# A change to a kernel

A Trainium2 kernel in raw Bass. Each change is traced through the code before it is run; then its result is given, and at the end why.

## The inputs

From the reference program:

~~~python
D_MODEL = 1024
BATCH = 1
SEQ = 1024
DEPTH = 1
DEC_BATCH = 8
DEC_SEQ = 4
PAST_LEN = 256
PAGE_SIZE = 128
N_META = 16
ATT_WIDTH = D_MODEL // 2
POOL_WIDTH = D_MODEL - ATT_WIDTH
N_ATT_HEADS = 4
HEAD_DIM = ATT_WIDTH // N_ATT_HEADS
QK_DIM = HEAD_DIM // 2
ROPE_DIM = QK_DIM // 4
ROPE_THETA = 500000.0
POOL_WINDOWS = (2, 4, 8, 16)
N_POOL_GROUPS = len(POOL_WINDOWS)
POOL_GROUP_DIM = POOL_WIDTH // N_POOL_GROUPS
POOL_STATE = max(POOL_WINDOWS) - 1
IN_WIDTH = 3 * ATT_WIDTH + POOL_WIDTH
N_KEYS = 128
N_EXPERTS = N_KEYS * N_KEYS
PEER_HEADS = 8
PEER_QDIM = 256
PEER_HALF = PEER_QDIM // 2
PEER_TOPK = 16
PEER_BLOCK = 128
Q_BLOCK = 128
EPS = 1e-6
NEG = -1e30
kernel_name = 'hymba_diffattn_pool_peer_step'
_drawn_inputs = setup_inputs
def setup_inputs(seed: int = 0) -> dict:
    key = jax.random.key(seed)
    ks = jax.random.split(key, 26)
    f32 = jnp.float32
    n_pages = PAST_LEN // PAGE_SIZE
    n_pool = (DEC_BATCH * n_pages * 5) // 4
    nrm = lambda k, s, sc: jax.random.normal(k, s, f32) * sc
    gain = lambda k, s: 1.0 + 0.05 * jax.random.normal(k, s, f32)
    perm = jax.random.permutation(ks[5], n_pool)[:DEC_BATCH * n_pages]
    return {
        'x_prompt': nrm(ks[0], (BATCH, SEQ, D_MODEL), 1.0),
        'x_sample': nrm(ks[1], (DEC_BATCH, DEC_SEQ, D_MODEL), 1.0),
        'cache_k': nrm(ks[2], (DEPTH, n_pool, PAGE_SIZE, N_ATT_HEADS, 2 * QK_DIM), 1.0),
        'cache_v': nrm(ks[3], (DEPTH, n_pool, PAGE_SIZE, N_ATT_HEADS, HEAD_DIM), 1.0),
        'state_pool': nrm(ks[4], (DEPTH, DEC_BATCH, POOL_STATE, POOL_WIDTH), 1.0),
        'page_table': perm.reshape(DEC_BATCH, n_pages).astype(jnp.int32),
        'meta_tokens': nrm(ks[6], (N_META, D_MODEL), 1.0),
        'norm1_g': gain(ks[7], (DEPTH, D_MODEL)),
        'w_in': nrm(ks[8], (DEPTH, D_MODEL, IN_WIDTH), D_MODEL ** -0.5),
        'q_norm_g': gain(ks[9], (DEPTH, QK_DIM)),
        'k_norm_g': gain(ks[10], (DEPTH, QK_DIM)),
        'lambda_q1': nrm(ks[11], (DEPTH, QK_DIM), 0.1),
        'lambda_k1': nrm(ks[12], (DEPTH, QK_DIM), 0.1),
        'lambda_q2': nrm(ks[13], (DEPTH, QK_DIM), 0.1),
        'lambda_k2': nrm(ks[14], (DEPTH, QK_DIM), 0.1),
        'subln_g': gain(ks[15], (DEPTH, HEAD_DIM)),
        'w_pool': nrm(ks[16], (DEPTH, N_POOL_GROUPS, POOL_GROUP_DIM, POOL_GROUP_DIM), POOL_GROUP_DIM ** -0.5),
        'b_pool': nrm(ks[17], (DEPTH, N_POOL_GROUPS, POOL_GROUP_DIM), 0.02),
        'pool_scale': gain(ks[18], (DEPTH, POOL_WIDTH)),
        'w_out': nrm(ks[19], (DEPTH, D_MODEL, D_MODEL), D_MODEL ** -0.5),
        'norm2_g': gain(ks[20], (DEPTH, D_MODEL)),
        'w_query': nrm(ks[21], (DEPTH, D_MODEL, PEER_HEADS * PEER_QDIM), D_MODEL ** -0.5),
        'sub_keys': nrm(ks[22], (DEPTH, PEER_HEADS, 2, N_KEYS, PEER_HALF), PEER_HALF ** -0.5),
        'w_u': nrm(ks[23], (DEPTH, N_EXPERTS, D_MODEL), D_MODEL ** -0.5),
        'w_v': nrm(ks[24], (DEPTH, N_EXPERTS, D_MODEL), 0.3),
    }
def setup_inputs(seed=0):
    import zlib
    import numpy as np
    out = dict(_drawn_inputs(seed))
    spreads = {}
    factors = {'b_pool': 3.407}
    for name, (base, spread) in spreads.items():
        noise = np.random.default_rng([zlib.crc32(name.encode()), seed]).standard_normal(out[name].shape)
        drawn = base * np.exp(spread * noise) if base else spread * noise
        out[name] = __import__('jax').numpy.asarray(drawn.astype(out[name].dtype))
    for name, factor in factors.items():
        out[name] = (out[name] * factor).astype(out[name].dtype)
    return out
~~~

## The kernel

This version passes the check below. Parts that the changes do not touch are left out, as marked.

~~~python
import math
from contextlib import ExitStack
import concourse.bass as bass
from concourse import mybir
import numpy as np
F32 = mybir.dt.float32
BF16 = mybir.dt.bfloat16
I32 = mybir.dt.int32
U32 = mybir.dt.uint32
ALU = mybir.AluOpType
ACT = mybir.ActivationFunctionType
AX = mybir.AxisListType
P = 128
D = 1024
DC = D // P
ATT = 512
HEADS = 4
QK = 64
ROPE = QK // 4
HALF = ROPE // 2
INW = 3 * ATT + 512
META = 16
SEQ = 1024
SEQS = 8
NEW = 4
PAST = 256
PAGE = 128
PAGES = PAST // PAGE
TILES = 9
LAST = TILES - 1
TAIL = META + SEQ - LAST * P
ROWS8 = TAIL + SEQS * NEW
KEYS = LAST * P
KTW = KEYS + ROWS8
WINDOWS = (2, 4, 8, 16)
STATE = 15
PH = 8
NK = 128
TOPK = 16
GROUPS = 2 * PH
PICKS = PH * TOPK
NEXP = NK * NK
EPS = 1e-6
NEG = -1e30
LAM_INIT = 0.8 - 0.6 * math.exp(-0.3 * 0)
SLOTS = 5
GRP = 4
SW = PAST + ROWS8
FOLD = 64
ROWSF = FOLD + ROWS8
TOPU = 10
_SHORT = -PICKS % SLOTS
_LONG = (PICKS - _SHORT * (SLOTS - 1)) // SLOTS
SLOT = [s for i in range(_LONG + _SHORT) for s in range(SLOTS - 1 if 10 <= i < 10 + _SHORT else SLOTS)]
USE = [SLOT[:k + 1].count(SLOT[k]) for k in range(PICKS)]
KVBUF = 3
EARLY = 1
def keys_of(t):
    return min(t + 1, LAST) * P
def blocks_of(t):
    return keys_of(t) // P
class Plan:
# ... lines 63 to 74 left out
    gate = top + tops
    promote = gate + 1
    sample0, samplew = project + 6, 20
    sample_out = sample0 + samplew * SEQS // GRP
    residual, x1n_free = 16, 24
    @classmethod
    def head(cls, k, at, h):
        return [i for i, a in enumerate(at) if k == cls.head0 + cls.headw * h + a]
    @classmethod
    def choice(cls, k):
        return [divmod(i, TOPU) for i in range(4 * TOPU) if k == cls.top + i * cls.tops // (4 * TOPU)]
class Counter:
    def __init__(self, eng):
        self.eng, self.count = eng, {}
    def __call__(self, sem, more=1):
        self.count[sem] = self.count.get(sem, 0) + more
        return self.count[sem]
    def settle(self):
        for sem, n in self.count.items():
            self.eng.sem_inc(sem, -n)
        self.count = {}
def build(nc, x, xT, g1T, w_in, gqk, cs, mt, mst, state, w_pool, b_poolT, scaleT, wqT, skT, g2T, g2b, lams,
          rows01, w_out, subT, mask, mext, msam, ktc, vc, pages, wuv, iota,
          y_all, k_all, v_all, p_last, state_old):
    with ExitStack() as ctx:
        def sb(name, n, dt=F32):
            return ctx.enter_context(nc.sbuf_tensor(name, [P, n], dt))
        def pb(name, n):
            return ctx.enter_context(nc.psum_tensor(name, [P, n], F32))
        def sem(name):
            return ctx.enter_context(nc.semaphore(name))
        sam_dram = nc.dram_tensor("sam_dram", [P, ATT], F32).ap()
        qp_dram = nc.dram_tensor("qp_dram", [TILES, P, 1024], F32).ap()
        big1 = sb("big1", 16384)
        big2 = sb("big2", 16384)
        KT = sb("KT", HEADS * KTW)
        V = sb("V", TILES * ATT)
# ... lines 112 to 120 left out
        fold_id = sb("fold_id", ROWS8)
        diag = sb("diag", SLOTS * P)
        idx_n = sb("idx_n", PICKS, I32)
        idx_c = sb("idx_c", PICKS, I32)
        gate_n = sb("gate_n", PICKS)
        gate_c = sb("gate_c", PICKS)
        dots = sb("dots", SLOTS)
        gel = sb("gel", SLOTS)
        amp = sb("amp", SLOTS)
        iota16 = sb("iota16", TOPK)
        sm = sb("sm", P)
# ... lines 132 to 134 left out
        w_out_sb = big1[:, 0:8192].rearrange("p (c n) -> p c n", c=DC)
        ring = [big1[:, 8192 + 2048 * i:8192 + 2048 * (i + 1)] for i in range(4)] + [slot5[:, :]]
        att = maskw
        w_route = big2[:, :].rearrange("p (c n) -> p c n", c=DC)
        KT3 = KT[:, :].rearrange("p (h n) -> p h n", h=HEADS)
        V3 = V[:, :].rearrange("p (t n) -> p t n", t=TILES)
        def part(lo, n):
            return big2[:, lo:lo + n]
# ... lines 143 to 173 left out
        QZ = diag[:, 0:P * (1 + HEADS)]
        AZ = ring[4][:, 0:P * (1 + 3 * HEADS)]
        PT = ring[4][:, P * (1 + 3 * HEADS):2 * D].rearrange("p (k n) -> p k n", k=3)
# ... lines 177 to 182 left out
        def col(i, n=1):
            return sm[:, i:i + n]
# ... lines 185 to 197 left out
        Y = pb("Y", 1024)
        S0 = pb("S0", 1024)
        S1 = pb("S1", 1024)
        T = pb("T", 512)
        O = pb("O", 512)
        S = [S0, S1]
# ... lines 204 to 209 left out
        pe_own, act_own, dve_own, pool_own = sem("pe_own"), sem("act_own"), sem("dve_own"), sem("pool_own")
# ... lines 211 to 270 left out
        kv_free = sem("kv_free")
        kv_in = [sem(f"kv_in{i}") for i in range(KVBUF)]
        sam_in = sem("sam_in")
        sam_min, sam_exp, sam_a = sem("sam_min"), sem("sam_exp"), sem("sam_a")
        sam_store, sam_kept = sem("sam_store"), sem("sam_kept")
        add_free, add_in = sem("add_free"), sem("add_in")
        qz_ready, qz_free = sem("qz_ready"), sem("qz_free")
        pt_ready = sem("pt_ready")
        idx_lo, idx_hi = sem("idx_lo"), sem("idx_hi")
        slot_free = [sem(f"slot_free{s}") for s in range(SLOTS)]
        landed = [sem(f"landed{s}") for s in range(SLOTS)]
        dot_ready = sem("dot_ready")
        diag_ready = sem("diag_ready")
        y_ready = sem("y_ready")
        y_free = sem("y_free")
        y_store = sem("y_store")
        y_stored = sem("y_stored")
        x1n_read = sem("x1n_read")
        gate_ready = sem("gate_ready")
        block = ctx.enter_context(nc.Block())
        def exp_of(c, t):
            return e_first[c] if t == 0 else [e0, e1][c][:, 0:keys_of(t)]
        def bank_of(c, t):
            return S0[:, 512 * c:512 * c + P] if t == 0 else S[c][:, 0:keys_of(t)]
        def tile_rows(t):
            return P if not isinstance(t, int) or t < LAST else ROWS8
        @block.sync
        def _(sp):
            n = Counter(sp)
            def head_load(t, par):
                sp.wait_ge(in_free, n(in_free))
                sp.dma_start(hxT[par], xT[t]).then_inc(xT_in[par], 16)
                sp.dma_start(hx[par], x[t]).then_inc(x_in[par], 16)
                sp.dma_start(hcs[par], cs[t]).then_inc(cs_in[par], 16)
                sp.dma_start(hmt[par], mt[t]).then_inc(mt_in[par], 16)
            def head_store(t, par):
                r = tile_rows(t)
                sp.wait_ge(k_store, n(k_store))
                sp.dma_start(k_all[t][0:r, :], hqk[par][0:r, 512:1024]).then_inc(stored, 16)
                sp.wait_ge(v_store, n(v_store))
                sp.dma_start(v_all[t][0:r, :], V3[0:r, t, :]).then_inc(stored, 16)
                if r < P:
                    sp.dma_start(p_last, hp[par][0:r, :]).then_inc(stored, 16)
                sp.wait_ge(qp_store, n(qp_store, 2))
                sp.dma_start(qp_dram[t], hqp[par]).then_inc(stored, 16)
                sp.wait_ge(stored, n(stored, 64 if r < P else 48))
                sp.sem_inc(qk_free, 1)
            sp.dma_start(hg1, g1T).then_inc(c_pool, 16)
            head_load(0, 0)
            for c in range(DC):
                sp.dma_start(w_in_sb[:, :, c, :], w_in[c].rearrange("p (q n) -> p q n", q=4)).then_inc(c_w_in[c], 16)
                if c == 3:
# ... lines 323 to 325 left out
                    sp.dma_start(g2c, g2T).then_inc(c_dve, 16)
                    sp.dma_start(subc, subT).then_inc(c_dve, 16)
                    sp.dma_start(r01, rows01).then_inc(c_dve, 16)
                    sp.dma_start(emask[:, :], mext).then_inc(c_dve, 16)
                    sp.dma_start(att[:, 0:256], lams).then_inc(c_dve, 16)
                    sp.dma_start(g2w[:, :], g2b).then_inc(c_dve, 16)
                    sp.dma_start(iota16[:, :], iota).then_inc(c_dve, 16)
            sp.dma_start(hwp, w_pool).then_inc(c_pe, 16)
            sp.dma_start(hst[0:SEQS * STATE, :], state).then_inc(c_pe, 16)
            sp.dma_start(hmst[0:SEQS * STATE, :], mst).then_inc(c_pe, 16)
            sp.dma_start(skT_sb, skT).then_inc(c_pe, 16)
            sp.dma_start(pt[0:1, :], pages).then_inc(c_sp, 16)
            sp.dma_start(state_old, state.rearrange("(b j) n -> b j n", b=SEQS)[:, NEW:STATE, :]).then_inc(stored, 16)
            sp.wait_ge(stored, n(stored, 16))
# ... lines 340 to 353 left out
            def a_load(t):
                sp.wait_ge(a_over, n(a_over))
                sp.dma_start(mask_sb, mask[t]).then_inc(mask_in, 16)
                sp.dma_start(qpw[:, :], qp_dram[t]).then_inc(qp_in, 16)
            def x_load(t):
                sp.wait_ge(x1n_free, n(x1n_free))
                sp.dma_start(x1n, x[t]).then_inc(x1_in, 16)
            def sample_load():
                for g in range(SEQS // GRP):
                    sp.dma_start(msam_sb[g], msam[g]).then_inc(sam_in, 16)
                sp.dma_start(sam_q.rearrange("p h n -> p (h n)"), qp_dram[LAST][:, 0:512]).then_inc(sam_in, 16)
                for i in range(2 * SEQS):
# ... lines 366 to 377 left out
            def y_out(t):
                r = tile_rows(t)
                sp.wait_ge(y_store, n(y_store))
                sp.dma_start(y_all[t][0:r, :], (aT if r == P else e0)[0:r, :]).then_inc(stored, 16)
                sp.wait_ge(stored, n(stored, 16))
                sp.sem_inc(y_stored, 1)
            a_load(0)
            x_load(0)
            sp.wait_ge(folded, n(folded))
            sp.dma_start(w_out_sb, w_out.rearrange("(c p) n -> p c n", p=P)).then_inc(wo_in, 16)
            sp.wait_ge(folded, n(folded))
            sample_load()
            a_load(1)
            n.settle()
            with sp.Fori(0, LAST - 1) as t:
                x_load(t + 1)
                a_load(t + 2)
                y_out(t)
                n.settle()
            x_load(LAST)
            sp.wait_ge(add_free, n(add_free))
# ... lines 399 to 402 left out
        def _(pool):
            n = Counter(pool)
            pool.memset(ident[:, :], 0.0).then_inc(pool_own, 1)
            pool.memset(hp[1], 0.0).then_inc(p0_ready, 1)
            pool.wait_ge(pool_own, n(pool_own))
            pool.affine_select(out=ident[:, :], in_=ident[:, :], compare_op=ALU.not_equal, fill=1.0,
                               base=0, pattern=[[-1, P]], channel_multiplier=1).then_inc(pool_own, 1)
            pool.wait_ge(pool_own, n(pool_own))
            pool.memset(fold_id[:, :], 0.0).then_inc(pool_own, 1)
            pool.wait_ge(pool_own, n(pool_own))
            for base in (0, -FOLD):
                pool.affine_select(out=fold_id[:, :], in_=fold_id[:, :], compare_op=ALU.not_equal, fill=1.0,
                                   base=base, pattern=[[-1, ROWS8]], channel_multiplier=1).then_inc(pool_own, 1)
                pool.wait_ge(pool_own, n(pool_own))
            pool.sem_inc(ident_pe, 1)
            pool.sem_inc(ident_act, 1)
            pool.wait_ge(c_pool, n(c_pool, 16))
            n.settle()
            def head(par):
                pool.wait_ge(xT_in[par], n(xT_in[par], 16))
                v = hxT[par].rearrange("p (c n) -> p c n", c=DC)
                pool.tensor_tensor(v, v, hg1.unsqueeze(2).to_broadcast([P, DC, P]), ALU.mult).then_inc(pool_own, 1)
                pool.wait_ge(pool_own, n(pool_own))
                pool.sem_inc(xg_ready, 1)
            with pool.Fori(0, LAST // 2):
                head(0)
                head(1)
                n.settle()
            head(0)
            pool.sem_inc(head_over, 1)
            n.settle()
            def gather(r, steps):
                for k in range(steps):
                    if k == 0:
                        pool.wait_ge(idx_lo, n(idx_lo))
                    if k == PICKS // 2:
                        pool.wait_ge(idx_hi, n(idx_hi))
                    pool.wait_ge(slot_free[SLOT[k]], n(slot_free[SLOT[k]]))
                    pool.indirect_dma_start(ring[SLOT[k]][0:r, :], None, wuv,
                                            bass.IndirectOffsetOnAxis(ap=idx_c[0:r, k:k + 1], axis=0)
                                            ).then_inc(landed[SLOT[k]], 16)
                n.settle()
            with pool.Fori(0, LAST):
                gather(P, PICKS)
            gather(ROWSF, PICKS // 2)
        @block.tensor
        def _(pe):
            n = Counter(pe)
            def head(par, first=False, last=False):
                pe.wait_ge(xg_ready, n(xg_ready))
                if first:
                    pe.wait_ge(z_free, n(z_free, 4))
                    for c in range(DC):
                        pe.wait_ge(c_w_in[c], n(c_w_in[c], 16))
                        for q in range(4):
                            mm = pe.matmul(zbank[q], hxT[par][:, c * P:(c + 1) * P], w_in_sb[:, q, c, :],
                                           start=(c == 0), stop=(c == DC - 1), skip_group_check=True)
                            if c == DC - 1:
                                mm.then_inc(z_ready, 1)
                else:
                    for q in range(4):
                        pe.wait_ge(z_free, n(z_free))
# ... lines 465 to 484 left out
                for g in range(4):
                    s = slice(g * P, (g + 1) * P)
                    pe.matmul(dTp[:, s], hp[par][:, s], hmt[par][:, s], start=True, stop=False)
                    mm = pe.matmul(dTp[:, s], hp[1 - par][:, s], hmt[par][:, 512 + g * P:512 + (g + 1) * P],
                                   start=False, stop=not last)
# ... lines 490 to 509 left out
            def fold(j):
                if j % 4 == 0:
                    pe.wait_ge(wq_in[j // 4], n(wq_in[j // 4], 16))
                pe.wait_ge(fold_free, n(fold_free))
                for c in range(DC):
                    mm = pe.matmul(fold_bank[j % 2][:, c * P:(c + 1) * P], wqT_sb[:, j, c * P:(c + 1) * P],
                                   skT_sb[:, j, :], start=True, stop=True)
                mm.then_inc(fold_ready, 1)
# ... lines 518 to 588 left out
            def sample_flip():
                pe.wait_ge(sam_a, n(sam_a))
                pe.wait_ge(t_free, n(t_free))
                pe.transpose(T[:, 0:P], Ps[:, 0:P], ident[:, :])
                pe.transpose(T[:, P:2 * P], Ps[:, P:2 * P], ident[:, :])
                pe.transpose(T[0:ROWS8, 2 * P:3 * P], Ps[:, 2 * P:SW], ident[:, :]).then_inc(t_ready, 1)
# ... lines 595 to 610 left out
            def flip_att():
                pe.wait_ge(att_ready, n(att_ready))
                pe.wait_ge(t_free, n(t_free))
                for h in range(HEADS):
                    mm = pe.transpose(T[:, h * P:(h + 1) * P], att[:, h * P:(h + 1) * P], ident[:, :])
                mm.then_inc(t_ready, 1)
            def project(u):
                c, m = divmod(u, 2)
                if u == 0:
                    pe.wait_ge(t_evac, n(t_evac))
                    pe.wait_ge(s_free, n(s_free))
                lhs = aT[:, c * P:(c + 1) * P] if c < HEADS else pyT[:, c - HEADS, :]
                mm = pe.matmul(S0[:, m * 512:(m + 1) * 512], lhs, w_out_sb[:, c, m * 512:(m + 1) * 512],
                               start=(c == 0), stop=(c == DC - 1), skip_group_check=True)
                if u == 2 * DC - 1:
                    mm.then_inc(proj_ready, 1)
            def flip_x1(m):
                if m == 0:
                    pe.wait_ge(x1_ready, n(x1_ready))
                pe.wait_ge(t_free, n(t_free))
                for i in range(4):
                    b = 4 * m + i
                    mm = pe.transpose(T[:, i * P:(i + 1) * P], x1n[:, b * P:(b + 1) * P], ident[:, :])
                mm.then_inc(t_ready, 1)
            def route(u):
                q, c = divmod(u, DC)
                if u == 0:
                    pe.wait_ge(t_evac, n(t_evac, 2))
                    pe.wait_ge(s_free, n(s_free))
                mm = pe.matmul(route_bank[q], aT[:, c * P:(c + 1) * P], w_route[:, c, q * 512:(q + 1) * 512],
                               start=(c == 0), stop=(c == DC - 1), skip_group_check=True)
                if c == DC - 1:
                    mm.then_inc(route_ready, 1)
            def a_part(k, t):
                at = Plan
                for h in range(HEADS):
                    for u in at.head(k, at.scores, h):
                        scores_of(h, u, t)
                    for m in at.head(k, at.flip, h):
                        flip(m, t)
                    for u in at.head(k, at.values, h):
                        values(h, u, t)
                if t == 0 and k == at.project:
                    pe.wait_ge(wo_ready, n(wo_ready))
                if t == 0 and k == at.route:
                    pe.wait_ge(route_w, n(route_w))
                if t == 0:
                    for g in range(SEQS // GRP):
                        s = at.sample0 + at.samplew * g
                        for i in range(GRP):
                            if k == s + 2 * i + 1:
                                sample_scores(GRP * g + i)
                            if k == s + 12 + 2 * i + 1:
                                sample_values(GRP * g + i)
                        if k == s + 10:
                            sample_flip()
                if k == at.flip_att:
                    flip_att()
                if at.project <= k < at.project + 2 * DC:
                    project(k - at.project)
                for m in range(2):
                    if k == at.flip_x1[m]:
                        flip_x1(m)
                if at.route <= k < at.route + 4 * DC:
                    route(k - at.route)
            def g_step(k, r, steps):
                s = SLOT[k]
                w = P if r == P else ROWS8
                if k == 0:
                    pe.wait_ge(y_free, n(y_free))
                pe.wait_ge(diag_ready, n(diag_ready))
                for m in range(2):
                    mm = pe.matmul(Y[0:w, m * 512:(m + 1) * 512], diag[0:r, s * P:s * P + w],
                                   ring[s][0:r, D + m * 512:D + (m + 1) * 512],
                                   start=(k == 0), stop=(k == steps - 1), skip_group_check=True)
                mm.then_inc(slot_free[s] if k < steps - 1 else y_ready, 1)
                if k == Plan.residual:
                    for m in range(2):
                        mm = pe.matmul(Y[0:w, m * 512:(m + 1) * 512], ident[:, 0:w], x1n[:, m * 512:(m + 1) * 512],
                                       start=False, stop=False, skip_group_check=True)
                    mm.then_inc(x1n_read, 1)
            for j in range(GROUPS):
                fold(j)
                for k in range(3 * j, 3 * j + 3):
                    a_part(k, 0)
            for k in range(3 * GROUPS, PICKS):
                a_part(k, 0)
            for t in range(LAST):
                for k in range(PICKS):
                    g_step(k, P, PICKS)
                    a_part(k, t + 1)
            for k in range(PICKS // 2):
                g_step(k, ROWSF, PICKS // 2)
        @block.scalar
        def _(act):
            n = Counter(act)
            act.sem_inc(z_free, 4)
            act.sem_inc(qTp_free, 1)
            act.sem_inc(t_free, 1)
            act.sem_inc(o_free, 1)
            act.wait_ge(eps_ready, n(eps_ready))
            n.settle()
            def head(par, t):
                act.wait_ge(x_in[par], n(x_in[par], 16))
# ... lines 715 to 740 left out
                act.activation(hdT, dTp, ACT.Copy).then_inc(dT_ready, 1)
            with act.Fori(0, LAST // 2) as j:
                head(0, 2 * j)
                head(1, 2 * j + 1)
# ... lines 745 to 752 left out
            def exps(c, t):
                last = t == LAST
                act.wait_ge(nm_ready, n(nm_ready))
                e = exp_of(c, t)
                act.activation(e, e, ACT.Exp, scale=-1.0, bias=nm[:, c:c + 1],
                               accum_out=sums[:, c:c + 1]).then_inc(act_own, 1)
                if last:
                    act.activation([ex0, ex1][c], [ex0, ex1][c], ACT.Exp, scale=-1.0, bias=nm[:, c:c + 1],
                                   accum_out=sums[:, 2 + c:3 + c]).then_inc(act_own, 1)
                act.wait_ge(act_own, n(act_own, 2 if last else 1))
                if c == 1:
                    act.sem_inc(exp_ready, 1)
            def evac(dst, src):
                act.wait_ge(t_ready, n(t_ready))
                act.activation(dst, src, ACT.Copy).then_inc(act_own, 1)
                act.wait_ge(act_own, n(act_own))
                act.sem_inc(t_free, 1)
                act.sem_inc(t_evac, 1)
# ... lines 771 to 823 left out
                        act.activation(work[:, q * 512:(q + 1) * 512], route_bank[q], ACT.Copy, scale=r2)\
                            .then_inc(act_own, 1)
                        act.wait_ge(act_own, n(act_own))
                        act.sem_inc(sc_ready, 1)
                        if q == 3:
                            act.sem_inc(s_free, 1)
                if k == at.gate + 1:
                    act.wait_ge(gexp_in, n(gexp_in))
                    act.activation(gate_n[:, :], gate_n[:, :], ACT.Exp).then_inc(gexp_out, 1)
            def g_step(k, r):
                s = SLOT[k]
                w = P if r == P else ROWS8
                act.wait_ge(dot_ready, n(dot_ready))
                act.activation(gel[0:r, s:s + 1], dots[0:r, s:s + 1], ACT.Gelu).then_inc(act_own, 1)
                act.wait_ge(act_own, n(act_own))
                if k == 0:
                    act.wait_ge(gate_ready, n(gate_ready))
                    act.activation(gate_c[:, :], gate_n[:, :], ACT.Copy).then_inc(act_own, 1)
                    act.wait_ge(act_own, n(act_own))
                    if r < P:
                        act.activation(gate_c[FOLD:ROWSF, 0:PICKS // 2], gate_n[0:ROWS8, PICKS // 2:], ACT.Copy)\
                            .then_inc(act_own, 1)
                        act.wait_ge(act_own, n(act_own))
                act.activation(amp[0:r, s:s + 1], gel[0:r, s:s + 1], ACT.Copy, scale=gate_c[0:r, k:k + 1])\
                    .then_inc(act_own, 1)
                act.wait_ge(act_own, n(act_own))
                act.activation(diag[0:r, s * P:s * P + w], (ident if r == P else fold_id)[0:r, 0:w], ACT.Copy,
                               scale=amp[0:r, s:s + 1]).then_inc(diag_ready, 1)
            for k in range(PICKS):
                a_part(k, 0)
            for t in range(LAST):
                for k in range(PICKS):
                    g_step(k, P)
                    a_part(k, t + 1)
            for k in range(PICKS // 2):
                g_step(k, ROWSF)
        @block.vector
        def _(dve):
            n = Counter(dve)
            dve.memset(eps, EPS).then_inc(dve_own, 1)
            dve.wait_ge(dve_own, n(dve_own))
            dve.sem_inc(eps_ready, 1)
            dve.sem_inc(in_free, 2)
            dve.sem_inc(qk_free, 2)
            dve.sem_inc(kTp_free, 1)
            dve.sem_inc(py_free, 1)
            dve.sem_inc(s_free, 1)
            dve.sem_inc(kv_free, KVBUF)
            dve.sem_inc(y_stored, 1)
            dve.sem_inc(slot_free[0], 1)
            dve.sem_inc(slot_free[1], 1)
            dve.sem_inc(x1n_free, 1)
            dve.wait_ge(c_dve, n(c_dve, 10 * 16))
            for i in range(2):
                dve.tensor_tensor_reduce(out=att[:, i * 128:i * 128 + QK], in0=att[:, i * 128:i * 128 + QK],
                                         in1=att[:, i * 128 + QK:(i + 1) * 128], scale=1.0, scalar=0.0,
                                         op0=ALU.mult, op1=ALU.add, accum_out=lamt[:, i:i + 1]).then_inc(dve_own, 1)
                dve.wait_ge(dve_own, n(dve_own))
            dve.sem_inc(lam_ready, 1)
            dve.sem_inc(a_over, 1)
            n.settle()
            def head(par, t):
                dve.wait_ge(sq_ready, n(sq_ready))
# ... lines 887 to 937 left out
            dve.wait_ge(dve_own, n(dve_own))
            dve.tensor_scalar(coef[:, 1:2], lamt[:, 0:1], -LAM_INIT, None, ALU.add).then_inc(dve_own, 1)
            dve.wait_ge(dve_own, n(dve_own))
            dve.memset(coef[:, 0:1], 1.0).then_inc(dve_own, 1)
# ... lines 942 to 946 left out
            def fold(j):
                dve.wait_ge(fold_ready, n(fold_ready))
                dve.tensor_tensor(w_route[:, :, j * P:(j + 1) * P],
                                  fold_bank[j % 2][:, :].rearrange("p (c n) -> p c n", c=DC),
                                  g2c.unsqueeze(2).to_broadcast([P, DC, P]), ALU.mult).then_inc(dve_own, 1)
                dve.wait_ge(dve_own, n(dve_own))
                dve.sem_inc(fold_free, 1)
                if j % (GROUPS // 2) == GROUPS // 2 - 1:
                    dve.sem_inc(folded, 1)
            def scale_w_out():
                dve.sem_inc(route_w, 1)
                dve.wait_ge(wo_in, n(wo_in, 16))
                for c in range(HEADS):
                    dve.tensor_scalar(w_out_sb[:, c, :], w_out_sb[:, c, :], subc, 1.0 - LAM_INIT, ALU.mult, ALU.mult)\
                        .then_inc(dve_own, 1)
                dve.wait_ge(dve_own, n(dve_own, HEADS))
                dve.sem_inc(wo_ready, 1)
# ... lines 964 to 987 left out
            def combine(part, t):
                last, e0, e1 = t == LAST, exp_of(0, t), exp_of(1, t)
                if part == 0:
# ... lines 991 to 995 left out
                    dve.wait_ge(dve_own, n(dve_own))
                    dve.tensor_tensor(rc, rc, coef[:, 2:4] if last else coef[:, 0:2], ALU.mult).then_inc(dve_own, 1)
                    dve.wait_ge(dve_own, n(dve_own))
                    dve.tensor_scalar(e1, e1, rc[:, 1:2], None, ALU.mult).then_inc(dve_own, 1)
                    if last:
                        dve.tensor_scalar(ex1, ex1, rc[:, 1:2], None, ALU.mult).then_inc(dve_own, 1)
                    dve.wait_ge(dve_own, n(dve_own, 2 if last else 1))
                else:
                    dve.scalar_tensor_tensor(e0, e0, rc[:, 0:1], e1, ALU.mult, ALU.add).then_inc(dve_own, 1)
                    if last:
                        dve.scalar_tensor_tensor(ex0, ex0, rc[:, 0:1], ex1, ALU.mult, ALU.add).then_inc(dve_own, 1)
                    dve.wait_ge(dve_own, n(dve_own, 2 if last else 1))
                    dve.sem_inc(a_ready, 1)
            def sample(k, g, s):
# ... lines 1010 to 1033 left out
                if k == s + 10:
# ... lines 1035 to 1038 left out
                    dve.wait_ge(dve_own, n(dve_own))
                    dve.tensor_scalar(Ps, Ps, src, None, ALU.mult).then_inc(sam_a, 1)
                for i in range(GRP):
                    b = GRP * g + i
                    if k == s + 12 + 2 * i:
                        if i == 0:
                            dve.wait_ge(pt_ready, n(pt_ready))
                        else:
                            dve.wait_ge(qz_free, n(qz_free))
                            dve.sem_inc(kv_free, 1)
                        for kind in range(PAGES + 1):
                            r = slice(0, P if kind < PAGES else ROWS8)
                            src4 = PT[r, kind, i * 32:(i + 1) * 32].rearrange("p (h n) -> p h n", h=HEADS)
                            to = AZ[r, P + P * HEADS * kind:P + P * HEADS * (kind + 1)]\
# ... lines 1053 to 1057 left out
                if k == s + 19:
                    dve.wait_ge(qz_free, n(qz_free))
                    dve.sem_inc(kv_free, 1)
            def sample_out():
                dve.tensor_copy(sam_o, sam_y).then_inc(dve_own, 1)
                dve.wait_ge(dve_own, n(dve_own))
                dve.sem_inc(sam_store, 1)
                dve.sem_inc(y_free, 1)
                for s in range(2, SLOTS):
                    dve.sem_inc(slot_free[s], 1)
            def top16(values, indices, source, which, lo):
                m = len(which)
                for g in which:
                    dve.max(values[:, g, lo:lo + 8], source[:, g, :]).then_inc(dve_own, 1)
                dve.wait_ge(dve_own, n(dve_own, m))
                for g in which:
                    dve.max_index(indices[:, g, lo:lo + 8], values[:, g, lo:lo + 8], source[:, g, :])\
                        .then_inc(dve_own, 1)
                dve.wait_ge(dve_own, n(dve_own, m))
                if lo == 0:
                    for g in which:
                        dve.match_replace(source[:, g, :], values[:, g, lo:lo + 8], source[:, g, :], -3e38)\
                            .then_inc(dve_own, 1)
                    dve.wait_ge(dve_own, n(dve_own, m))
# ... lines 1082 to 1096 left out
            def top_part(q, u):
# ... lines 1098 to 1116 left out
                if u == 8:
                    tp = qpw[:, 896:1024].bitcast(U32)[:, ks]
                    tmp = idx_n[:, ks].bitcast(U32)
                    for op, by, to in ((ALU.logical_shift_right, 4, posa), (ALU.bitwise_and, TOPK - 1, posb)):
                        dve.tensor_scalar(tmp, tp, by, None, op).then_inc(dve_own, 1)
                        dve.wait_ge(dve_own, n(dve_own))
                        dve.tensor_copy(to[:, ks], tmp).then_inc(dve_own, 1)
# ... lines 1124 to 1132 left out
            def a_part(k, t):
# ... lines 1134 to 1185 left out
                if k == at.gate + 2:
# ... lines 1187 to 1194 left out
                    dve.sem_inc(a_over, 1)
            def promote_lo(last=False):
                half = slice(0, PICKS // 2)
                dve.tensor_copy(idx_c[:, half], idx_n[:, half]).then_inc(dve_own, 1)
                dve.wait_ge(dve_own, n(dve_own))
                if last:
                    dve.tensor_copy(idx_c[FOLD:ROWSF, half], idx_n[0:ROWS8, PICKS // 2:]).then_inc(dve_own, 1)
                    dve.wait_ge(dve_own, n(dve_own))
                dve.sem_inc(idx_lo, 1)
            def promote(last=False):
                if not last:
                    dve.tensor_copy(idx_c[:, PICKS // 2:], idx_n[:, PICKS // 2:]).then_inc(dve_own, 1)
                    dve.wait_ge(dve_own, n(dve_own))
                    dve.sem_inc(idx_hi, 1)
                dve.scalar_tensor_tensor(h2c[:, :], x1n, r2, g2w[:, :], ALU.mult, ALU.mult).then_inc(dve_own, 1)
                dve.wait_ge(dve_own, n(dve_own))
                if last:
                    dve.tensor_copy(h2c[FOLD:ROWSF, :], h2c[0:ROWS8, :]).then_inc(dve_own, 1)
                    dve.wait_ge(dve_own, n(dve_own))
                dve.sem_inc(gate_ready, 1)
            def g_step(t, k, r):
                s = SLOT[k]
                dve.wait_ge(landed[s], t * (16 * SLOT.count(s)) + 16 * USE[k])
                dot = dve.tensor_tensor_reduce(out=ring[s][0:r, 0:D], in0=ring[s][0:r, 0:D], in1=h2c[0:r, :],
                                               scale=1.0, scalar=0.0, op0=ALU.mult, op1=ALU.add,
                                               accum_out=dots[0:r, s:s + 1])
                if k < PICKS - 1:
                    dot.then_inc(dot_ready, 1)
                else:
                    dot.then_inc(dve_own, 1)
                    dve.wait_ge(dve_own, n(dve_own))
                    dve.sem_inc(dot_ready, 1)
            def finish(r, last_slot):
                dve.wait_ge(y_ready, n(y_ready))
                dve.sem_inc(slot_free[last_slot], 1)
                dve.tensor_copy((aT if r == P else e0)[0:r, :], Y[0:r, :]).then_inc(dve_own, 1)
                dve.wait_ge(dve_own, n(dve_own))
                dve.sem_inc(y_free, 1)
                dve.sem_inc(y_store, 1)
            def g_rest(t, last):
                for k in range(EARLY, PICKS):
                    g_step(t, k, P)
                    if k == Plan.x1n_free:
                        dve.wait_ge(x1n_read, n(x1n_read))
                        dve.sem_inc(x1n_free, 1)
                    a_part(k, t + 1)
                    if k == Plan.promote:
                        promote_lo(last)
            def turn(t, last):
                promote(last)
                for k in range(EARLY):
                    g_step(t, k, ROWSF if last else P)
                finish(P, SLOT[PICKS - 1])
            for j in range(GROUPS):
                fold(j)
                for k in range(3 * j, 3 * j + 3):
                    a_part(k, 0)
            scale_w_out()
            for k in range(3 * GROUPS, PICKS):
                a_part(k, 0)
                if k == Plan.promote:
                    promote_lo()
            dve.wait_ge(sam_kept, n(sam_kept))
            promote()
            for k in range(EARLY):
                g_step(0, k, P)
            for t in range(LAST):
                g_rest(t, t == LAST - 1)
                turn(t + 1, t == LAST - 1)
            for k in range(EARLY, PICKS // 2):
                g_step(LAST, k, ROWSF)
            finish(ROWS8, SLOT[PICKS // 2 - 1])
def rotary_table():
    pos = np.zeros(TILES * P)
    pos[:META + SEQ] = np.arange(META + SEQ)
    pos[META + SEQ:LAST * P + ROWS8] = PAST + np.arange(SEQS * NEW) % NEW
    inv = (np.float32(500000.0) ** (-np.arange(0, ROPE, 2, dtype=np.float32) / ROPE)).astype(np.float32)
    ang = (pos.astype(np.float32)[:, None] * inv[None, :]).astype(np.float64)
    return np.concatenate([np.cos(ang), np.sin(ang)], 1).astype(np.float32).reshape(TILES, P, ROPE)
def pool_tables():
    cur = np.zeros((TILES, P, 2, 4, P), np.float32)
    old = np.zeros((SEQS, STATE, 4, P), np.float32)
    for g, w in enumerate(WINDOWS):
        for t in range(TILES):
            for p in range(P if t < LAST else TAIL):
                pos = t * P + p
                for q in range(max(0, pos - w + 1), pos + 1):
                    cur[t, q % P, 0 if q // P == t else 1, g, p] += np.float32(1.0) / np.float32(min(pos + 1, w))
                cur[t, p, 0, g, p] -= 1
        for b in range(SEQS):
            for s in range(NEW):
                p = TAIL + NEW * b + s
                for q in range(s - w + 1, s + 1):
                    if q >= 0:
                        cur[LAST, TAIL + NEW * b + q, 0, g, p] += 1.0 / w
                    else:
                        old[b, STATE + q, g, p] += 1.0 / w
                cur[LAST, p, 0, g, p] -= 1
    return cur.reshape(TILES, P, 1024), old.reshape(SEQS * STATE, 512)
def masks(bf16):
    full = np.full((TILES, P, KEYS), NEG, np.float32)
    for t in range(TILES):
        for p in range(P):
            full[t, p, :t * P + p + 1] = 0
    extra = np.full((P, ROWS8), NEG, np.float32)
    for p in range(TAIL):
        extra[p, :p + 1] = 0
# ... lines 1302 to 1309 left out
def kernel(x_prompt, x_sample, cache_k, cache_v, state_pool, page_table, meta_tokens, norm1_g, w_in,
# ... lines 1311 to 1314 left out
    from concourse.bass_utils import run_bass_kernel_spmd
    a = {k: np.asarray(v) for k, v in dict(
        x_prompt=x_prompt, x_sample=x_sample, cache_k=cache_k, cache_v=cache_v, state_pool=state_pool,
        page_table=page_table, meta_tokens=meta_tokens, norm1_g=norm1_g, w_in=w_in, q_norm_g=q_norm_g,
        k_norm_g=k_norm_g, lambda_q1=lambda_q1, lambda_k1=lambda_k1, lambda_q2=lambda_q2,
        lambda_k2=lambda_k2, subln_g=subln_g, w_pool=w_pool, b_pool=b_pool, pool_scale=pool_scale,
        w_out=w_out, norm2_g=norm2_g, w_query=w_query, sub_keys=sub_keys, w_u=w_u, w_v=w_v).items()}
    def wide(row):
        return np.broadcast_to(row.reshape(1, -1), (P, row.size))
    x = np.zeros((TILES * P, D), np.float32)
    x[:META] = a["meta_tokens"]
    x[META:META + SEQ] = a["x_prompt"][0]
    x[META + SEQ:LAST * P + ROWS8] = a["x_sample"].reshape(-1, D)
    x = x.reshape(TILES, P, D)
    mt, mst = pool_tables()
    mask, mext, msam = masks(ml_dtypes.bfloat16)
    rows01 = np.zeros((P, 3), np.float32)
    rows01[:TAIL, 0] = 1
    comp = np.arange(P) // NEW % 2
    rows01[:, 1], rows01[:, 2] = comp == 0, comp == 1
    n_pool = a["cache_k"].shape[1]
    ins = dict(
# ... lines 1337 to 1340 left out
        gqk=np.concatenate([wide(np.tile(a["q_norm_g"], 8)), wide(np.tile(a["k_norm_g"], 8))], 1),
# ... lines 1342 to 1345 left out
        wqT=a["w_query"][0].T.reshape(GROUPS, P, D),
        skT=a["sub_keys"][0].reshape(GROUPS, NK, P).transpose(2, 0, 1),
        g2T=a["norm2_g"].reshape(DC, P).T, g2b=wide(a["norm2_g"]),
        lams=np.concatenate([wide(a[k]) for k in ("lambda_q1", "lambda_k1", "lambda_q2", "lambda_k2")], 1),
        rows01=rows01, w_out=a["w_out"][0], subT=a["subln_g"].reshape(P, 1),
        mask=mask, mext=mext, msam=msam,
        ktc=a["cache_k"][0].transpose(0, 3, 2, 1).reshape(n_pool, P, HEADS * PAGE),
        vc=a["cache_v"][0].reshape(n_pool, PAGE, HEADS * P),
        pages=a["page_table"].reshape(1, -1),
        wuv=np.concatenate([a["w_u"][0], a["w_v"][0]], 1),
        iota=wide(np.arange(TOPK, dtype=np.float32)),
    )
    outs = dict(y_all=(TILES, P, D), k_all=(TILES, P, 512), v_all=(TILES, P, 512), p_last=(ROWS8, 512),
                state_old=(SEQS, STATE - NEW, 512))
    nc = bacc.Bacc("TRN2", target_bir_lowering=False, num_devices=1)
    args, arrays = [], {}
    for name, v in ins.items():
        arrays["in_" + name] = v = np.ascontiguousarray(v)
        args.append(nc.dram_tensor("in_" + name, v.shape, mybir.dt.from_np(v.dtype), kind="ExternalInput").ap())
    for name, shape in outs.items():
        args.append(nc.dram_tensor("out_" + name, shape, F32, kind="ExternalOutput").ap())
# ... lines 1367 to 1371 left out
    return (y[META:n_p].reshape(1, SEQ, D), y[n_p:n_all].reshape(SEQS, NEW, D),
            k[:n_p].reshape(1, 1, n_p, HEADS, P), v[:n_p].reshape(1, 1, n_p, HEADS, P),
            p_new[TAIL - STATE:TAIL].reshape(1, 1, STATE, 512),
            k[n_p:n_all].reshape(1, SEQS, NEW, HEADS, P), v[n_p:n_all].reshape(1, SEQS, NEW, HEADS, P),
            np.concatenate([res["out_state_old"], p_new[TAIL:].reshape(SEQS, NEW, 512)], 1)[None])
~~~

## The check

Each version is built for the chip and then run in the instruction-level simulator with its race detector on. The run must end, and the outputs must be finite and agree with the reference within bounds. A version can fail by a data race, a semaphore race, a deadlock, NaN or inf, wrong values, a read of memory that it has not written, or a refusal by the build. The simulator fills memory that was never written with NaN and refuses most reads of bytes that still belong to an earlier tile.

## Change 1, to the kernel above

~~~diff
--- before.py
+++ after.py
@@ -94,7 +94,7 @@
             self.eng.sem_inc(sem, -n)
         self.count = {}
 def build(nc, x, xT, g1T, w_in, gqk, cs, mt, mst, state, w_pool, b_poolT, scaleT, wqT, skT, g2T, g2b, lams,
-          rows01, w_out, subT, mask, mext, msam, ktc, vc, pages, wuv, iota,
+          rows01, w_out, subT, mask, mext, msam, ktc, vc, pages, wu, wv, iota,
           y_all, k_all, v_all, p_last, state_old):
     with ExitStack() as ctx:
         def sb(name, n, dt=F32):
@@ -277,8 +277,10 @@
         qz_ready, qz_free = sem("qz_ready"), sem("qz_free")
         pt_ready = sem("pt_ready")
         idx_lo, idx_hi = sem("idx_lo"), sem("idx_hi")
-        slot_free = [sem(f"slot_free{s}") for s in range(SLOTS)]
-        landed = [sem(f"landed{s}") for s in range(SLOTS)]
+        u_free = [sem(f"u_free{s}") for s in range(SLOTS)]
+        v_free = [sem(f"v_free{s}") for s in range(SLOTS)]
+        u_landed = [sem(f"u_landed{s}") for s in range(SLOTS)]
+        v_landed = [sem(f"v_landed{s}") for s in range(SLOTS)]
         dot_ready = sem("dot_ready")
         diag_ready = sem("diag_ready")
         y_ready = sem("y_ready")
@@ -432,15 +434,23 @@
             pool.sem_inc(head_over, 1)
             n.settle()
             def gather(r, steps):
-                for k in range(steps):
+                for k in range(steps + 1):
                     if k == 0:
                         pool.wait_ge(idx_lo, n(idx_lo))
-                    if k == PICKS // 2:
+                    if k == PICKS // 2 and k < steps:
                         pool.wait_ge(idx_hi, n(idx_hi))
-                    pool.wait_ge(slot_free[SLOT[k]], n(slot_free[SLOT[k]]))
-                    pool.indirect_dma_start(ring[SLOT[k]][0:r, :], None, wuv,
-                                            bass.IndirectOffsetOnAxis(ap=idx_c[0:r, k:k + 1], axis=0)
-                                            ).then_inc(landed[SLOT[k]], 16)
+                    if k < steps:
+                        s = SLOT[k]
+                        pool.wait_ge(u_free[s], n(u_free[s]))
+                        pool.indirect_dma_start(ring[s][0:r, 0:D], None, wu,
+                                                bass.IndirectOffsetOnAxis(ap=idx_c[0:r, k:k + 1], axis=0)
+                                                ).then_inc(u_landed[s], 16)
+                    if k > 0:
+                        s = SLOT[k - 1]
+                        pool.wait_ge(v_free[s], n(v_free[s]))
+                        pool.indirect_dma_start(ring[s][0:r, D:2 * D], None, wv,
+                                                bass.IndirectOffsetOnAxis(ap=idx_c[0:r, k - 1:k], axis=0)
+                                                ).then_inc(v_landed[s], 16)
                 n.settle()
             with pool.Fori(0, LAST):
                 gather(P, PICKS)
@@ -673,17 +683,18 @@
                         flip_x1(m)
                 if at.route <= k < at.route + 4 * DC:
                     route(k - at.route)
-            def g_step(k, r, steps):
+            def g_step(t, k, r, steps):
                 s = SLOT[k]
                 w = P if r == P else ROWS8
                 if k == 0:
                     pe.wait_ge(y_free, n(y_free))
+                pe.wait_ge(v_landed[s], t * (16 * SLOT.count(s)) + 16 * USE[k])
                 pe.wait_ge(diag_ready, n(diag_ready))
                 for m in range(2):
                     mm = pe.matmul(Y[0:w, m * 512:(m + 1) * 512], diag[0:r, s * P:s * P + w],
                                    ring[s][0:r, D + m * 512:D + (m + 1) * 512],
                                    start=(k == 0), stop=(k == steps - 1), skip_group_check=True)
-                mm.then_inc(slot_free[s] if k < steps - 1 else y_ready, 1)
+                mm.then_inc(v_free[s] if k < steps - 1 else y_ready, 1)
                 if k == Plan.residual:
                     for m in range(2):
                         mm = pe.matmul(Y[0:w, m * 512:(m + 1) * 512], ident[:, 0:w], x1n[:, m * 512:(m + 1) * 512],
@@ -697,10 +708,10 @@
                 a_part(k, 0)
             for t in range(LAST):
                 for k in range(PICKS):
-                    g_step(k, P, PICKS)
+                    g_step(t, k, P, PICKS)
                     a_part(k, t + 1)
             for k in range(PICKS // 2):
-                g_step(k, ROWSF, PICKS // 2)
+                g_step(LAST, k, ROWSF, PICKS // 2)
         @block.scalar
         def _(act):
             n = Counter(act)
@@ -836,6 +847,7 @@
                 act.wait_ge(dot_ready, n(dot_ready))
                 act.activation(gel[0:r, s:s + 1], dots[0:r, s:s + 1], ACT.Gelu).then_inc(act_own, 1)
                 act.wait_ge(act_own, n(act_own))
+                act.sem_inc(u_free[s], 1)
                 if k == 0:
                     act.wait_ge(gate_ready, n(gate_ready))
                     act.activation(gate_c[:, :], gate_n[:, :], ACT.Copy).then_inc(act_own, 1)
@@ -870,8 +882,9 @@
             dve.sem_inc(s_free, 1)
             dve.sem_inc(kv_free, KVBUF)
             dve.sem_inc(y_stored, 1)
-            dve.sem_inc(slot_free[0], 1)
-            dve.sem_inc(slot_free[1], 1)
+            for s in range(2):
+                dve.sem_inc(u_free[s], 1)
+                dve.sem_inc(v_free[s], 1)
             dve.sem_inc(x1n_free, 1)
             dve.wait_ge(c_dve, n(c_dve, 10 * 16))
             for i in range(2):
@@ -1064,7 +1077,8 @@
                 dve.sem_inc(sam_store, 1)
                 dve.sem_inc(y_free, 1)
                 for s in range(2, SLOTS):
-                    dve.sem_inc(slot_free[s], 1)
+                    dve.sem_inc(u_free[s], 1)
+                    dve.sem_inc(v_free[s], 1)
             def top16(values, indices, source, which, lo):
                 m = len(which)
                 for g in which:
@@ -1201,7 +1215,10 @@
                     dve.tensor_copy(idx_c[FOLD:ROWSF, half], idx_n[0:ROWS8, PICKS // 2:]).then_inc(dve_own, 1)
                     dve.wait_ge(dve_own, n(dve_own))
                 dve.sem_inc(idx_lo, 1)
-            def promote(last=False):
+            def promote(t, last=False):
+                if t > 0:
+                    s = SLOT[PICKS - 1]
+                    dve.wait_ge(v_landed[s], t * 16 * SLOT.count(s))
                 if not last:
                     dve.tensor_copy(idx_c[:, PICKS // 2:], idx_n[:, PICKS // 2:]).then_inc(dve_own, 1)
                     dve.wait_ge(dve_own, n(dve_own))
@@ -1214,7 +1231,7 @@
                 dve.sem_inc(gate_ready, 1)
             def g_step(t, k, r):
                 s = SLOT[k]
-                dve.wait_ge(landed[s], t * (16 * SLOT.count(s)) + 16 * USE[k])
+                dve.wait_ge(u_landed[s], t * (16 * SLOT.count(s)) + 16 * USE[k])
                 dot = dve.tensor_tensor_reduce(out=ring[s][0:r, 0:D], in0=ring[s][0:r, 0:D], in1=h2c[0:r, :],
                                                scale=1.0, scalar=0.0, op0=ALU.mult, op1=ALU.add,
                                                accum_out=dots[0:r, s:s + 1])
@@ -1226,7 +1243,7 @@
                     dve.sem_inc(dot_ready, 1)
             def finish(r, last_slot):
                 dve.wait_ge(y_ready, n(y_ready))
-                dve.sem_inc(slot_free[last_slot], 1)
+                dve.sem_inc(v_free[last_slot], 1)
                 dve.tensor_copy((aT if r == P else e0)[0:r, :], Y[0:r, :]).then_inc(dve_own, 1)
                 dve.wait_ge(dve_own, n(dve_own))
                 dve.sem_inc(y_free, 1)
@@ -1241,7 +1258,7 @@
                     if k == Plan.promote:
                         promote_lo(last)
             def turn(t, last):
-                promote(last)
+                promote(t, last)
                 for k in range(EARLY):
                     g_step(t, k, ROWSF if last else P)
                 finish(P, SLOT[PICKS - 1])
@@ -1255,7 +1272,7 @@
                 if k == Plan.promote:
                     promote_lo()
             dve.wait_ge(sam_kept, n(sam_kept))
-            promote()
+            promote(0)
             for k in range(EARLY):
                 g_step(0, k, P)
             for t in range(LAST):
@@ -1352,7 +1369,8 @@
         ktc=a["cache_k"][0].transpose(0, 3, 2, 1).reshape(n_pool, P, HEADS * PAGE),
         vc=a["cache_v"][0].reshape(n_pool, PAGE, HEADS * P),
         pages=a["page_table"].reshape(1, -1),
-        wuv=np.concatenate([a["w_u"][0], a["w_v"][0]], 1),
+        wu=a["w_u"][0],
+        wv=a["w_v"][0],
         iota=wide(np.arange(TOPK, dtype=np.float32)),
     )
     outs = dict(y_all=(TILES, P, D), k_all=(TILES, P, 512), v_all=(TILES, P, 512), p_last=(ROWS8, 512),
~~~

### Trace

1. Hunks in order.
- `build` signature: `wuv` becomes `wu, wv`.
- Semaphores: `slot_free`, `landed` become `u_free`, `v_free`, `u_landed`, `v_landed`, five each.
- `gather`: trips 0..steps. U of pick k goes to `ring[s][0:r, 0:D]`; V of pick k-1 goes to `ring[s][0:r, D:2 * D]`.
- PE `g_step`: takes t, waits `v_landed[s]`, increments `v_free[s]`.
- ACT `g_step`: `act.sem_inc(u_free[s], 1)` after the Gelu.
- DVE start and `sample_out`: seed both free sets.
- `promote(t, last)`: for t > 0, a wait on `v_landed` of the last slot.
- DVE `g_step`: waits `u_landed`. `finish`: increments `v_free[last_slot]`.
- Host: the concatenation is replaced by two arrays.

2. Arguments and shapes. The `ins` order ends `pages, wu, wv, iota`, matching the signature. Each table is [16384, 1024], each destination [r, 1024] fp32, and the offset column is `idx_c[0:r, k:k + 1]`. The halves are contiguous, and together they write the 2048 columns one gather wrote before. No SBUF is added.

3. Slots. `_SHORT` = -128 % 5 = 2 and `_LONG` = 120 / 5 = 24. Groups 10 and 11 are short. Picks 0..49 cycle slots 0..4, picks 50..57 are two runs of 0..3, and picks 58 on cycle 0..4. `SLOT[63]` is 0, `SLOT[127]` is 4. Slots 0..3 occur 26 times, slot 4 occurs 24 times.

4. Does the gather loop stall? Trip 0 issues U0, trip 1 issues U1 and V0, trip 2 needs `u_free[2]`, which `sample_out` supplies. V0 was already issued, so pick 0 can proceed. Trip 5 issues U5 after Gelu 0, then V4 on its seed. Trip 6 issues U6 after Gelu 1, then V5 after matmul 0. Gelu 1 does not depend on V5. Trip 128 issues V127 after matmul 122, which needs no V gather later than V122. The closing 64-step gather has trip 64, which takes V63 and skips `idx_hi`. No cycle appears.

5. Counts. Per tile, each slot's waits on `u_free` equal its Gelus. For `v_free`, 127 matmul increments plus one from `finish(P, 4)` give 128. The seed is the one token ahead, and `settle` subtracts what was consumed. `v_landed` and `u_landed` targets are t * 416 + 16 * USE for slot 0, t * 384 + ... for slot 4, never reset. A second U on a slot cannot be in flight before the first was waited for, since Gelu lies between; a second V needs the matmul. So the full-16 rule is respected and no semaphore race shows.

6. Is the U half safe when ACT frees it? The dot increments `dot_ready` on its completion, or goes through `dve_own` at k = 127. ACT waits for it, runs Gelu, waits `act_own`, then frees. The dot's ring write and the read of `dots[:, s]` are both over. The U half holds.

7. What else did the old `slot_free` order? Each pick also uses `diag[:, s * P:...]`. ACT writes it: `act.activation(diag[0:r, s * P:s * P + w], ...).then_inc(diag_ready, 1)`. PE reads it as the stationary operand. ACT has no wait on PE before that write. Formerly the chain was matmul k, `slot_free[s]`, gather k+5, `landed[s]`, dot k+5, `dot_ready`, ACT. So matmul k was over before `diag[s]` was rewritten.

8. Follow the new chain in the closing loop, `g_step(k, ROWSF)`, picks 0 and 5, both slot 0, where no `a_part` runs.
- ACT at pick 5 waits `dot_ready`. DVE's dot 5 waits `u_landed[0]` from U5.
- U5 waits `u_free[0]`, which ACT gave right after Gelu 0, before it even wrote diag for pick 0.
- On the Pool queue U5 follows V3, whose `v_free[3]` token comes from the previous tile (matmul 126). V4 comes after U5 and waits `v_free[4]`, given by `finish` of the earlier tile.
- So nothing before ACT's diag write of pick 5 implies matmul 0 of this tile. PE may still be short of matmul 0.
ACT's write of `diag[:, 0:P]` and PE's read of it are unordered.

9. A middle trip: k = 30 and 35, slot 0. U35 follows V33, which waited for matmul 28. Matmul 30's completion reaches only V35, issued after U36. Dot 35 and diag 35 therefore have matmul 28 behind them, not 30. The gap is two picks at every such step. In the short run, 50 and 54 on slot 0: U54 follows V52, which waited for matmul 47 (slot 2's previous use), so matmul 50 is not covered either.

10. Could another edge close it? ACT's `gate_ready` wait is at k = 0 only and comes from DVE, which has not waited on PE for this tile. `act_own` is ACT's own. PE's new `v_landed` wait only delays PE further, letting ACT run ahead. ACT's `a_part` is partly left out and may wait on PE at some steps, but the final 64 picks call only `g_step`. DVE in that loop waits only on `u_landed`, so the order from PE that comes through it is only what steps 8 and 9 found on the Pool queue, and at pick 5 that does not include matmul 0. Engines have separate instruction streams ordered only by semaphores ("Trainium Architecture — The Big Picture" in the Trainium skill). The finding stands.

11. `gate_c` and `amp` are read by ACT alone after `act_own` waits, so they are unaffected.

12. Index overwrite. `promote(t)` waits only for V127 on slot 4 before rewriting the high half of `idx_c`. V127 followed matmul 122, so V123..V126 are issued, but their completion is not waited for by DVE. The Trainium skill says completion is not ordered across DMAs; when the Q7 cores read the offsets against that is not stated. This is a second possible race, weaker than step 8. For `promote_lo`, `Plan.promote` rests on left-out lines, so its margin is not judged.

13. Weighing. The forecast is a data race: ACT's rewrite of `diag` for the next use of a slot against the PE matmul still entitled to read it. The missing edge exists on every schedule in the closing loop. Stale or overwritten amplitudes would give wrong values, but the race detector should report first. The index race ranks behind. Deadlock and semaphore counts came out clean.

Verdict before the run: it fails with a data race (chance of passing: 6 in 100).

### Result

The version failed with a data race.

~~~text
RaceCondition: Single-core race (core 0)
WRITE(diag) without proper synchronization with prior op READ(diag) which is PE instruction #876, but this WRITE is only synchronized with PE instructions through #874.
Prior Instruction I-3223 :  PE Matmult out=[dt.float32@Y_set+512:[[1024, 128], [1, 512]]] in=[dt.float32@big1_set+9728:[[16384, 128], [1, 512]], dt.float32@diag_set:[[640, 128], [1, 128]]] start_tensor_calc=True stop_tensor_calc=False tile_size=(128, 128) tile_position=(0, 0)  update:S[v_free0]++1
Current Instruction I-9117 : ACT Activation wait:S[act_own]>=38 out=[dt.float32@diag_set:[[640, 128], [1, 128]]] in=[dt.float32@ident_set:[[128, 128], [1, 128]], 0, dt.float32@amp_set:[[5, 128], [1, 1]], 0] func=ActivationFunctionType.Copy  update:S[diag_ready]++1
~~~

## Trying a fix

Steps 7 to 9 found it. I-3223's start flag, `diag` offset 0 and `v_free0` mark matmul 0 on slot 0, PE #876; ACT I-9117 rewrites `diag`, synchronized only through #874. ACT needs the `v_landed` edge. Step 12's offsets, V123 to V126, need the same wait in `promote`.

~~~diff
--- before.py
+++ after.py
@@ -842,5 +842,5 @@
                     act.wait_ge(gexp_in, n(gexp_in))
                     act.activation(gate_n[:, :], gate_n[:, :], ACT.Exp).then_inc(gexp_out, 1)
-            def g_step(k, r):
+            def g_step(t, k, r):
                 s = SLOT[k]
                 w = P if r == P else ROWS8
@@ -860,4 +860,5 @@
                     .then_inc(act_own, 1)
                 act.wait_ge(act_own, n(act_own))
+                act.wait_ge(v_landed[s], t * (16 * SLOT.count(s)) + 16 * USE[k])
                 act.activation(diag[0:r, s * P:s * P + w], (ident if r == P else fold_id)[0:r, 0:w], ACT.Copy,
                                scale=amp[0:r, s:s + 1]).then_inc(diag_ready, 1)
@@ -866,8 +867,8 @@
             for t in range(LAST):
                 for k in range(PICKS):
-                    g_step(k, P)
+                    g_step(t, k, P)
                     a_part(k, t + 1)
             for k in range(PICKS // 2):
-                g_step(k, ROWSF)
+                g_step(LAST, k, ROWSF)
         @block.vector
         def _(dve):
@@ -1218,6 +1219,6 @@
             def promote(t, last=False):
                 if t > 0:
-                    s = SLOT[PICKS - 1]
-                    dve.wait_ge(v_landed[s], t * 16 * SLOT.count(s))
+                    for s in range(SLOTS):
+                        dve.wait_ge(v_landed[s], t * 16 * SLOT.count(s))
                 if not last:
                     dve.tensor_copy(idx_c[:, PICKS // 2:], idx_n[:, PICKS // 2:]).then_inc(dve_own, 1)
~~~

V of pick k is issued only after `v_free[s]` reports the slot's previous matmul, so ACT's wait orders the `diag` rewrite behind that read. No cycle arises: V of pick k needs Gelu k-4 at most and earlier matmuls. Later increments on a slot follow the counted ones through PE. `promote` now covers every V. Remaining risk: left-out `a_part` lines or `Plan.promote` relying on the old, tighter pacing. Chance of passing: 82 in 100.

The patched version passed the check.

The pass bears out the `diag` wait: the `promote` hunk waits only for V gathers of earlier tiles, so it cannot order matmul 0 before a rewrite at pick 5 of the same tile. The wait cures the fault, with slightly more order than needed. "ACT needs the `v_landed` edge" is too strict: an edge straight from the slot's previous matmul to ACT would do, while this wait also holds the rewrite for its own V gather. The split stays. "need the same wait" is unproven. "needs Gelu k-4 at most" is false: V53 to V60 need Gelu k-3, still acyclic. `promote_lo` has no V wait of its own; its order rests on `Plan.promote`, which depends on left-out lines. The patched version was not run on a chip.

## Why change 1 failed

A buffer may be rewritten only where the write is ordered after the completion of its earlier readers. The code and the message give the rule here; the Trainium skill's "Trainium Architecture — The Big Picture" adds that engines synchronise only through semaphores. Before the change, the joint gather's `landed[s]` carried that order, since the gather itself waited for the slot's matmul. A chip would be exposed too: ACT can overwrite weights that PE has not loaded (not run).

The trace in hindsight. The real cause was reached. Steps 7 and 8 decided it, and they hold.

Recounted: slots 0..3 occur 26 times and slot 4 occurs 24 times; `SLOT[126]` is 3; in the closing loop, U35 has matmuls only through 28 behind it, and U54 only through 47. Step 9's "two picks at every such step" does not hold throughout: at pick 54 the gap is three (50 against 47), and at pick 62 there is none, since U62 follows V60, which waited for matmul 56, while slot 4 was last used by pick 49.

Step 8 argued from the closing loop because `a_part` is partly left out. The reported pair lies in a full tile, which settles the doubt of step 10 for this pair: `a_part` did not order it.

Step 12's second race on `idx_c` in `promote` was not reported. The patched version waits there for all five slots; whether a chip would be exposed stays open.

To carry over. When one gather and its free semaphore are split in two, list every buffer whose reuse the old chain ordered (here `diag` among them) and check that its next write is still ordered after its earlier readers.
